# Hybrid transformer block: gated recurrence, attention, top-four mixture-of-experts feed-forward

A Trainium2 kernel in Tile, and a series of changes to it. Each change is traced through the code, then its result is given.

The kernel normalises and modulates 256 tokens of width 1024, projects them, runs a gated linear recurrence and attention side by side, merges both, and then applies 32 experts, four per token. Most projections split fp32 operands into a high and a low F32R part and add three matmuls in PSUM; ScalarE, VectorE and GpSimd evacuate, split and apply the pointwise steps. Weights stream through `ring`, 18 slots of one tag `w`, while PSUM is divided into three banks of tag `p` and five of tag `a`. The expert loop handles one expert of 64 slots per turn, with one place of double width, and conditional jobs at the end treat tokens that are still left over. Tile derives the semaphores from the reads and writes of each tile, and a tile waits at its first write until its tag has a free slot.

## The inputs

The reference program's inputs, by name, type and shape:

~~~text
x: float32 [1, 256, 1024]
c: float32 [1, 1024]
w_ada: float32 [1, 1024, 6144]
b_ada: float32 [1, 6144]
norm_pre_mix: float32 [1, 1024]
norm_post_mix: float32 [1, 1024]
norm_pre_ffn: float32 [1, 1024]
norm_post_ffn: float32 [1, 1024]
w_in: float32 [1, 1024, 5632]
b_in: float32 [1, 5632]
conv_w: float32 [1, 4, 1024]
conv_b: float32 [1, 1024]
rg_w_a: float32 [1, 16, 64, 64]
rg_b_a: float32 [1, 1024]
rg_w_x: float32 [1, 16, 64, 64]
rg_b_x: float32 [1, 1024]
rg_lambda: float32 [1, 1024]
attn_sinks: float32 [1, 16]
w_o_rnn: float32 [1, 1024, 1024]
w_o_attn: float32 [1, 1024, 1024]
w_out: float32 [1, 1024, 1024]
router_w: float32 [1, 1024, 32]
router_b: float32 [1, 32]
moe_w1: float32 [1, 32, 1024, 2048]
moe_b1: float32 [1, 32, 2048]
moe_w2: float32 [1, 32, 1024, 1024]
moe_b2: float32 [1, 32, 1024]
~~~

## The kernel

This version passes the check below. Parts that the changes do not touch are left out, as marked.

~~~python
import math
from contextlib import ExitStack
import concourse.bass as bass
import concourse.tile as tile
from concourse import mybir
from concourse._compat import with_exitstack
F32 = mybir.dt.float32
F32R = mybir.dt.float32r
I32 = mybir.dt.int32
AF = mybir.ActivationFunctionType
OP = mybir.AluOpType
AX = mybir.AxisListType
ENG = mybir.EngineType
P = 128
D = 1024
S = 256
KC = D // P
NH = 16
E = 32
CAP = 64
JOBS = 15
WIDE = 20
EPS = 1e-6
LIMIT = 7.0
ALPHA = 1.702
RING = 18
WARM = 5
KW = (2, 2, 1)
NEG = -1.0e30
PLAN = {0: ('', 'g0 s1'), 1: ('', 'h0 c1 s0 c0'), 2: ('A', 'g1 m1 A'), 3: ('R1 A M00 m0', 'h1 A R0 X00'), 4: ('d1 M01', 's3 X01'), 5: ('d0 M02', 'X02 E00 D0 A M10 A'), 6: ('', 'M11 N00 X10 M12'), 7: ('E01 s2 X11 N01', 'X12 T000 A'), 8: ('P00 T010', 'E10 c2 A T011'), 9: ('P01 m2', 'N10 c3 E11'), 10: ('', 'N11 D1 g3 q0 q1 S0 T100'), 11: ('P10 A T110', 'R2 T111 g2 m3'), 12: ('R3 P11', 'h2 A'), 13: ('S1', 'h3 d2 D2 d3 D3 A'), 14: ('', 'q2 S2 q3 y0 S3'), 15: ('A y2', ''), 16: ('y1', 'A'), 17: ('', 'A y3'), 19: ('', 'A A')}
ISSUE = {-1: 'wwaww', 0: 'aw', 2: 'w', 5: 'a', 8: 'aw', 11: 'w', 14: 'aa', 19: 'aw', 21: 'w', 22: 'aw', 28: 'w', 29: 'w', 31: 'w', 33: 'a', 36: 'aa', 37: 'aw', 42: 'w', 43: 'wawwa', 49: 'w', 50: 'w', 52: 'awa', 54: 'w', 60: 'w', 64: 'e', 69: 'ww', 71: 'e', 72: 'e', 74: 'e', 76: 'eee'}
BIG = 3.0e38
VEC = {}
_o = 0
for _n, _w in (("b_ada", 48), ("n_pre_mix", 8), ("n_post_mix", 8), ("n_pre_ffn", 8), ("n_post_ffn", 8),
               ("b_xr", 8), ("b_gr", 8), ("b_q", 8), ("b_k", 2), ("b_ga_r", 8), ("b_ga_a", 8),
               ("cw0", 8), ("cw1", 8), ("cw2", 8), ("cw3", 8), ("cb", 8), ("rba", 8), ("rbx", 8), ("lam", 8)):
    VEC[_n] = (_o, _w)
    _o += _w
NVEC = _o
ROWS = {"v": (0, 256), "sink": (256, 16), "rb": (272, 32)}
NROW = 304
@with_exitstack
def tile_hybrid_block(ctx: ExitStack, tc: tile.TileContext, x_in, c, vecs, rows, w_ada, w_g1, w_qk, w_v, w_gate,
                      w_bd, w_or, w_oa, w_o, w_router, w1, b1, w2, b2, out):
    nc = tc.nc
    consts = ctx.enter_context(tc.tile_pool(name="consts", bufs=1))
    big = ctx.enter_context(tc.tile_pool(name="big", bufs=1))
    ring = ctx.enter_context(tc.tile_pool(name="ring", bufs=RING))
    sm = ctx.enter_context(tc.tile_pool(name="sm", bufs=2))
    psum = ctx.enter_context(tc.tile_pool(name="psum", bufs=1, space=bass.MemoryType.PSUM))
    before_experts = ExitStack()
    tmp = before_experts.enter_context(tc.tile_pool(name="tmp", bufs=5))
    ctx.enter_context(tc.manual_schedule())
    def wtile(src, shape, queue=nc.sync):
        t = ring.tile([P] + list(shape), F32, name="w", tag="w")
        queue.dma_start(out=t, in_=src)
        return t
    def rtile(shape, name):
        return ring.tile([P] + list(shape), F32, name=name, tag="w")
    def t2(shape=(512,), parts=P, name="t2"):
        return tmp.tile([parts] + list(shape), F32, name=name, tag="t2")
    def bank(tag, shape=(512,), parts=P):
        return psum.tile([parts] + list(shape), F32, name="bank_" + tag, tag=tag, bufs={"p": 3, "a": 5}[tag])
    x = big.tile([P, 2, D], F32, name="x", tag="x")
# ... lines 66 to 70 left out
    wada = [ring.tile([P, 2, D], F32, name="w", tag="w")]
    for n in range(2):
        nc.sync.dma_start(out=wada[0][:, n], in_=w_ada[0, :, n])
    vec = tmp.tile([P, NVEC], F32, name="vec", bufs=1)
    nc.scalar.dma_start(out=vec, in_=vecs)
    def v(name, j=None):
        o, w = VEC[name]
        return vec[:, o:o + w] if j is None else vec[:, o + j:o + j + 1]
    small = consts.tile([P, 8], F32, name="small")
# ... lines 80 to 88 left out
    ident = consts.tile([P, P], F32, name="ident")
    nc.vector.tensor_scalar(ident, diff, 0.0, None, op0=OP.is_equal)
    iota = consts.tile([P, S], F32, name="iota")
# ... lines 92 to 105 left out
    lt = consts.tile([P, 4, 8], F32, name="lt")
    ada = consts.tile([P, 48], F32, name="ada")
    junk = rtile((2, D), "junk")
    nc.scalar.activation(junk[:, 0], x[:, 0], AF.Square, accum_out=ssq[:, 0:1])
    nc.vector.scalar_tensor_tensor(junk[:, 1], x[:, 1], 1.0, x[:, 1], op0=OP.mult, op1=OP.mult,
                                   accum_out=ssq[:, 1:2])
    def ada_dot(wt, n, j):
        nc.vector.scalar_tensor_tensor(wt[:, n], wt[:, n], 1.0, sc_, op0=OP.mult, op1=OP.mult,
                                       accum_out=ada[:, j:j + 1])
    rt = sm.tile([P, 2], F32, name="rs")
# ... lines 116 to 131 left out
    scb = consts.tile([P, KC], F32, name="scb")
    ada_dot(wada[0], 1, 8)
    o_, _ = VEC["b_ada"]
    nc.vector.tensor_scalar(scb, vec[:, o_ + 8:o_ + 16], 1.0, None, op0=OP.add)
    hT = {}
    am = consts.tile([P, 2, KC], F32, name="am")
    xr = big.tile([P, KC, S + 3], F32, name="xr", tag="A")
    nc.vector.memset(xr[:, :, 0:3], 0.0)
    def split(w, pool=True, mid=lambda: None):
        hi, lo = [ring.tile([P, 2 * D], F32R, name=n_, tag="w") for n_ in ("hi", "lo")]
        parts = []
        for h in range(2):
            c_ = slice(h * D, (h + 1) * D)
            nc.scalar.activation(hi[:, c_], w[:, c_], AF.Copy)
            if h == 0:
                mid()
            (nc.gpsimd if h and pool else nc.vector).tensor_tensor(lo[:, c_], w[:, c_], hi[:, c_], op=OP.subtract)
            parts.append((hi[:, c_], lo[:, c_]))
        return parts
    THREE = ((0, 0), (0, 1), (1, 0))
    def mm3(o, w, z, start, stop, **kw):
        for i, (m, n) in enumerate(THREE):
            nc.tensor.matmul(o, w[m], z[n], start=start and i == 0, stop=stop and i == 2, **kw)
    hTh = big.tile([P, KC, S], F32R, name="hTh", tag="h")
    hTl = ring.tile([P, KC, S], F32R, name="hTl", tag="w")
    def split_h(k):
        nc.scalar.activation(hTh[:, k], hT[k], AF.Copy)
        nc.vector.tensor_tensor(hTl[:, k], hT[k], hTh[:, k], op=OP.subtract)
    def lru_scales():
        z, q, p = lt[:, 0], lt[:, 1], lt[:, 2]
        nc.vector.tensor_scalar(q, z, 2.0, None, op0=OP.add)
        nc.vector.reciprocal(q, q)
        nc.vector.tensor_tensor(z, z, q, op=OP.mult)
        nc.vector.tensor_tensor(q, z, z, op=OP.mult)
        nc.vector.tensor_scalar(p, q, 1.0 / 17, None, op0=OP.mult)
        for n in (15, 13, 11, 9, 7, 5, 3):
            nc.vector.scalar_tensor_tensor(p, p, 1.0 / n, q, op0=OP.add, op1=OP.mult)
        nc.vector.scalar_tensor_tensor(p, p, 1.0, z, op0=OP.add, op1=OP.mult)
        nc.vector.tensor_scalar(q, v("lam"), -0.5, 0.0, op0=OP.mult, op1=OP.max)
        nc.vector.tensor_tensor(p, p, q, op=OP.add)
        nc.vector.tensor_scalar(lt[:, 3], p, -16.0, None, op0=OP.mult)
        nc.vector.tensor_scalar(z, p, 16.0, None, op0=OP.mult)
    g1b = [bank("p") for _ in range(3)] + [bank("a") for _ in range(5)]
    PLAIN = 1
    def g1(f):
        return g1b[f // 2][:, (f % 2) * S:(f % 2 + 1) * S]
    for k in range(KC):
        if k:
            wada.append(rtile((2, D), "w"))
            for n in range(2):
                nc.sync.dma_start(out=wada[k][:, n], in_=w_ada[k, :, n])
            ada_dot(wada[k], 0, k)
            ada_dot(wada[k], 1, 8 + k)
        wt = rtile((2048,), "w")
        for h in range(2):
            nc.sync.dma_start(out=wt[:, h * D:(h + 1) * D], in_=w_g1[k, :, h * D:(h + 1) * D])
        nc.vector.scalar_tensor_tensor(am[:, 0, k:k + 1], ada[:, 8 + k:9 + k], scb[:, k:k + 1], v("n_pre_mix", k),
                                       op0=OP.add, op1=OP.mult)
        nc.vector.tensor_tensor(am[:, 1, k:k + 1], ada[:, k:k + 1], vec[:, o_ + k:o_ + k + 1], op=OP.add)
        if k == 1:
            lru_scales()
        hT[k] = t2((S,), name="hT")
        nc.vector.tensor_scalar(hT[k], xnT[:, k], am[:, 0, k:k + 1], am[:, 1, k:k + 1], op0=OP.mult, op1=OP.add)
        if k < PLAIN:
            for f in range(16):
                nc.tensor.matmul(g1(f), wt[:, f * P:(f + 1) * P], hT[k], start=k == 0 and f % 2 == 0, stop=False,
                                 skip_group_check=True)
        else:
            whl = split(wt, mid=lambda: split_h(k))
            for h in range(2):
                for i, (m, n) in enumerate(THREE):
                    for f in range(8):
                        nc.tensor.matmul(g1(8 * h + f), whl[h][m][:, f * P:(f + 1) * P], (hTh, hTl)[n][:, k], start=False,
                                         stop=k == KC - 1 and i == 2, skip_group_check=True)
        if 4 <= k < 4 + PLAIN:
            split_h(k - 4)
    gr = big.tile([P, KC, S], F32, name="gr", tag="gr")
    qT = big.tile([P, KC, S], F32, name="qT", tag="q")
    kT = big.tile([P, 2, S], F32, name="kT", tag="k")
    vv = big.tile([P, 2, S], F32, name="vv", tag="v")
    nc.vector.tensor_scalar(v("b_q"), v("b_q"), 0.125, None, op0=OP.mult)
    nc.vector.tensor_scalar(v("b_ga_r"), v("b_ga_r"), 0.5, None, op0=OP.mult)
    nc.vector.tensor_scalar(v("b_ga_a"), v("b_ga_a"), 0.5, None, op0=OP.mult)
    def mm_pair(w, z, mid, late=False):
        b = bank("p", (2, S))
        turns = [(n, i, k) for n in range(2) for i in range(3) for k in range(KC)]
        if late:
            turns.sort(key=lambda t: t[2])
        for j, (n, i, k) in enumerate(turns):
            if j == 3 * KC:
                mid()
            m, l = THREE[i]
            nc.tensor.matmul(b[:, n], w[n][m][:, k * P:(k + 1) * P], z[l][:, k],
                             start=k == 0 and i == 0 and (n == 0 or not late), stop=k == KC - 1 and i == 2,
                             skip_group_check=True)
        return b
    def mm_v(w, z, mid):
        mid()
        b = bank("p", (2, S))
        for t in range(2):
            for k in range(KC):
                mm3(b[:, t], [u[:, k, t * P:(t + 1) * P] for u in z],
                    [u[:, k % 4 * S:(k % 4 + 1) * S] for u in w[k // 4]], k == 0, k == KC - 1)
        return b
    def ev_k(b):
        for n in range(2):
            nc.scalar.activation(kT[:, n], b[:, n], AF.Identity, bias=v("b_k", n))
    def ev_q(i, b):
        for n in range(2):
            f = 2 * i + n
            nc.scalar.activation(qT[:, f], b[:, n], AF.Identity, bias=v("b_q", f), scale=0.125)
    def ev_v(b):
        nc.vector.tensor_tensor(vv, b, row[:, None, 0:256].to_broadcast([P, 2, S]), op=OP.add)
    mgate = {}
    def ev_gate(i, b):
        if i % 4 == 0:
            mgate[i // 4] = big.tile([P, KC, S], F32, name="mgate", tag="A" if i >= 4 else "sgr")
        for n in range(2):
            f = 2 * (i % 4) + n
            nc.scalar.activation(mgate[i // 4][:, f], b[:, n], AF.Tanh, scale=0.5,
                                 bias=v("b_ga_r" if i >= 4 else "b_ga_a", f))
    late = {}
    def ada_run(j):
        for n in range(2):
            ada_dot(late[j], n, 2 * j + n)
    xcs, U = {}, {}
    def unit(u):
        if u not in U:
            t = rtile((4, 2, S), "rnn")
            U[u] = [t[:, i] for i in range(4)]
        return U[u]
    def conv_start(u):
        xc = xcs[u] = t2((2, S), name="xc")
        for n in range(2):
            f = 2 * u + n
            nc.scalar.activation(xc[:, n], xr[:, f, 0:S], AF.Identity, scale=v("cw0", f), bias=v("cb", f))
    def conv(u):
        xc = xcs[u]
        for n in range(2):
            f = 2 * u + n
            for w in range(1, 4):
                nc.vector.scalar_tensor_tensor(xc[:, n], xr[:, f, w:w + S], v(f"cw{w}", f), xc[:, n],
                                               op0=OP.mult, op1=OP.add)
# ... lines 275 to 284 left out
    def rnn_gates(u, bb):
        _, r_, i_, a_ = unit(u)
        for n in range(2):
            f = 2 * u + n
            nc.scalar.activation(r_[:, n], bb[0][:, n], AF.Sigmoid, bias=v("rba", f))
            nc.scalar.activation(i_[:, n], bb[1][:, n], AF.Sigmoid, bias=v("rbx", f))
        nc.gpsimd.tensor_tensor(i_, xcs[u], i_, op=OP.mult)
    def gelu(u):
        g = gr[:, 2 * u:2 * u + 2]
        z = unit(u)[0]
        nc.vector.tensor_tensor(z, g, g, op=OP.mult)
        nc.vector.tensor_scalar(z, z, 0.044715, 1.0, op0=OP.mult, op1=OP.add)
        nc.gpsimd.tensor_tensor(z, z, g, op=OP.mult)
    def gelu2(u):
        g, z = gr[:, 2 * u:2 * u + 2], unit(u)[0]
        nc.scalar.activation(z, z, AF.Sigmoid, scale=2.0 * math.sqrt(2.0 / math.pi))
        nc.gpsimd.tensor_tensor(g, z, g, op=OP.mult)
    def decay(u):
        y, r_, i_, a_ = U[u]
        for n in range(2):
            f = 2 * u + n
            nc.scalar.activation(a_[:, n], r_[:, n], AF.Exp, scale=lt[:, 3, f:f + 1])
            nc.scalar.activation(r_[:, n], r_[:, n], AF.Tanh, scale=lt[:, 0, f:f + 1])
    def decay2(u):
        y, r_, i_, a_ = U[u]
        z = t2((2, S))
        nc.vector.tensor_tensor(z, a_, a_, op=OP.mult)
        nc.vector.scalar_tensor_tensor(r_, z, 1.0, r_, op0=OP.add, op1=OP.mult)
    def mult_sqrt(u):
        nc.scalar.activation(U[u][1], U[u][1], AF.Sqrt)
# ... lines 315 to 323 left out
    def y_parts(u):
        c_ = slice(2 * u, 2 * u + 2)
        y = gr[:, c_]
        if not yr:
            yr.extend(ring.tile([P, KC, S], F32R, name="yr", tag="w") for _ in range(2))
        nc.scalar.activation(yr[0][:, c_], y, AF.Copy)
        nc.vector.tensor_tensor(yr[1][:, c_], y, yr[0][:, c_], op=OP.subtract)
    slopes = [2.0 ** (-8.0 * (h + 1) / NH) for h in range(NH)]
    STEPS = ((0, (0, 1, 2, 3)), (1, (0, 1)), (1, (2, 3)))
# ... lines 333 to 344 left out
    def att_tile(pr, half, blk, g0):
        i = 6 * pr + 3 * half + blk + g0 // 2
        while len(hold) <= i // 4:
            hold.append(rtile((4, 512), "att"))
        return hold[i // 4][:, i % 4].rearrange("p (g n) -> p g n", n=P * (blk + 1))
    def att_max(pr, st, bb):
        if st == 0:
            mxs[pr] = sm.tile([P, 2, 8], F32, name="mx")
# ... lines 353 to 362 left out
        if st == 2:
            skp = row[:, None, 256 + 8 * pr:264 + 8 * pr].to_broadcast([P, 2, 8])
            nms[pr], ess[pr], dens[pr] = [sm.tile([P, 2, 8], F32, name=n_) for n_ in ("nm", "es", "den")]
# ... lines 366 to 399 left out
    def att_apply(pr, blk):
# ... lines 401 to 406 left out
        if not ya:
            ya.append(big.tile([P, KC, S], F32R, name="ya", tag="q"))
            ya.append(ring.tile([P, KC, S], F32R, name="ya", tag="w"))
# ... lines 410 to 412 left out
    W = [w_qk[i] for i in range(5)] + [w_v] + [w_gate[i] for i in range(8)]
    W += [w_oa[i] for i in range(4)] + [w_or[i] for i in range(4)] + [w_o[i] for i in range(4)]
    NW = len(W)
# ... lines 416 to 430 left out
    late_work = []
    def step(i, ev, mid=lambda: None):
        issue(3 * i)
        if i + 1 < NW:
            whl[i + 1] = split(w_in_[i + 1], i < 24)
        for f in late_work:
            f()
        issue(3 * i + 1)
        z = (hTh, hTl) if i < 14 else ya if i < 18 else yr
        if i >= 22:
            late_work.clear()
            return
        b = mm_v(whl.pop(i), z, mid) if i == 5 else mm_pair(whl.pop(i), z, mid, i in (14, 18))
        late_work[:] = [lambda: ev(b)]
        issue(3 * i + 2)
    issue(-1)
    row = tmp.tile([P, NROW], F32, name="row", bufs=1)
    nc.sync.dma_start(out=cb, in_=w_bd)
    nc.sync.dma_start(out=row, in_=bass.AP(tensor=rows.tensor, offset=rows.offset, ap=[[0, P], [1, NROW]]))
    rw = tmp.tile([P, KC, E], F32, name="rw", bufs=1)
# ... lines 451 to 476 left out
    def merge_a(i, b):
        c_ = slice(2 * i, 2 * i + 2)
        nc.vector.scalar_tensor_tensor(mg[:, c_], mgate[0][:, c_], 1.0, b, op0=OP.add, op1=OP.mult)
    def merge_r(i, b):
        if not mgp:
            mgp.extend(big.tile([P, KC, S], F32R, name="mgp", tag=tag) for tag in ("sgr", "gr"))
# ... lines 483 to 491 left out
    for i in range(22):
        if i == 14:
            mg = big.tile([P, KC, S], F32, name="mg", tag="h")
# ... lines 495 to 506 left out
    def spread(dst, col):
        for i in range(2):
            b = bank("p")
            for n in range(4):
                k = 4 * i + n
                nc.tensor.transpose(b[:, n * P:(n + 1) * P], col[:, k:k + 1].to_broadcast([P, P]), ident)
            nc.scalar.activation(dst(i), b, AF.Copy)
    rws = big.tile([P, 2, D], F32, name="rws", tag="h")
    b2s = [big.tile([E, 512], F32, name="b2s", tag=tag) for tag in ("k", "v")]
    for i in range(2):
        nc.scalar.dma_start(out=b2s[i], in_=b2[:, i * 512:(i + 1) * 512])
    b1t, b1r = [t2() for _ in range(2)], consts.tile([P, 2, 512], F32R, name="b1r")
# ... lines 519 to 521 left out
    sel = consts.tile([P, 64], F32R, name="sel")
    nc.vector.tensor_tensor(sel, ident[:, 0:64], ident[:, 64:128], op=OP.add)
    sel2 = consts.tile([64, E], F32R, name="sel2")
    nc.vector.tensor_tensor(sel2, ident[:64, 0:E], ident[:64, E:2 * E], op=OP.add)
    slot = consts.tile([P, 2], F32, name="slot")
# ... lines 527 to 538 left out
    h2T = big.tile([P, 2, KC, P], F32, name="h2T", tag="A")
    lg = consts.tile([P, 2, E + 4], F32, name="lg")
    nc.gpsimd.memset(lg[:, :, E:], -BIG)
    top = consts.tile([P, 2, 8], F32, name="top")
    mk = consts.tile([P, 2, E + 4], F32, name="mk")
    gate = consts.tile([P, 2, E], F32, name="gate")
    gslot = consts.tile([P, 4], F32, name="gslot")
    mask = consts.tile([P, 2, E], F32, name="mask")
    pos = consts.tile([P, 2, E], F32, name="pos")
    sums = consts.tile([P, 2, 4], F32, name="sums")
    mixb = {(t, h): bank("a") for t in range(2) for h in range(2)}
    def halves(h):
        return slice(h * 512, (h + 1) * 512)
    def w_out(t, ks):
        for h in range(2):
            for k in ks:
                w = whl[22 + k // 2][k % 2]
                mm3(mixb[t, h], [m_[:, k, t * P:(t + 1) * P] for m_ in mgp], [w_[:, halves(h)] for w_ in w], k == 0,
                    k == KC - 1)
    def square(src, t, i):
        j = t2()
        nc.scalar.activation(j, src, AF.Square, accum_out=sums[:, t, i:i + 1])
    def first_half(t, i, e=EPS):
        part = sm.tile([P, 1], F32, name="part")
        nc.vector.tensor_scalar(part, sums[:, t, i:i + 1], 1.0 / D, e, op0=OP.mult, op1=OP.add)
        return part
    def rstd2(t, i, part=None):
        part = first_half(t, i) if part is None else part
        r = sm.tile([P, 1], F32, name="rs2")
        nc.scalar.activation(r, sums[:, t, i + 1:i + 2], AF.Sqrt, bias=part, scale=1.0 / D)
        nc.vector.reciprocal(r, r)
        return r
    def residual(t, mid=lambda: None):
        m = [t2() for _ in range(2)]
        for h in range(2):
# ... lines 574 to 588 left out
        return part
    def norm2(t, part, mid=lambda: None):
        mid()
        r = rstd2(t, 2, part)
        nc.vector.tensor_scalar(ht[:, t, halves(0)], ht[:, t, halves(0)], r, None, op0=OP.mult)
        nc.scalar.activation(ht[:, t, halves(1)], ht[:, t, halves(1)], AF.Copy, scale=r)
# ... lines 595 to 603 left out
    def shifts():
        b = bank("p", (E,))
        for k in range(KC):
            nc.tensor.matmul(b, sh2[:, k:k + 1].to_broadcast([P, P]), rw[:, k], start=k == 0, stop=k == KC - 1)
        nc.vector.tensor_tensor(row[:, 272:304], row[:, 272:304], b, op=OP.add)
    def logits(t):
        lb = bank("p", (E,))
        for k in range(KC):
            nc.tensor.matmul(lb, h2T[:, t, k], rw[:, k], start=k == 0, stop=k == KC - 1)
        return lb
    def choose(t, lb):
        nc.vector.tensor_tensor(lg[:, t, :E], lb, row[:, 272:304], op=OP.add)
        nc.vector.max(out=top[:, t], in_=lg[:, t, :E])
        nc.vector.memset(top[:, t, 4:8], -BIG)
        nc.vector.match_replace(out=mk[:, t], in_to_replace=top[:, t], in_values=lg[:, t], imm_value=BIG)
        nc.vector.tensor_scalar(mask[:, t], mk[:, t, :E], 1.0e38, None, op0=OP.is_ge)
# ... lines 620 to 626 left out
    def weigh():
        nc.vector.tensor_scalar(nv, top[:, :, 0], -1.0, None, op0=OP.mult)
        for t in range(2):
            nc.scalar.activation(gate[:, t], lg[:, t, :E], AF.Exp, bias=nv[:, t:t + 1])
        for t in range(2):
            nc.vector.scalar_tensor_tensor(gate[:, t], gate[:, t], 1.0, mask[:, t], op0=OP.mult, op1=OP.mult,
# ... lines 633 to 636 left out
    xgs = {}
    hts = []
    def split_tokens():
        hth = big.tile([P, 2, D], F32R, name="hth", tag="q")
        htl = ring.tile([P, 2, D], F32R, name="htl", tag="w")
        for t in range(2):
            nc.scalar.activation(hth[:, t], ht[:, t], AF.Copy)
            nc.gpsimd.tensor_tensor(htl[:, t], ht[:, t], hth[:, t], op=OP.subtract)
        hts.extend((hth, htl))
    def slots(b, t, out):
        nc.vector.tensor_tensor(out, iota[:, None, 0:CAP].to_broadcast([P, 4, CAP]),
                                (pos if b == b0 else posw)[:, t, 4 * b:4 * b + 4, None].to_broadcast([P, 4, CAP]), op=OP.is_equal)
    def gather(b, i, ts=range(2), ps=None):
        if b not in xgs:
            pms = t3("pm", (2, 4, CAP), F32R)
            for t in range(2):
                slots(b, t, pms[:, t])
            xgs[b] = (big.tile([P, KC, 4, CAP], F32, name="xg", tag="A" if b % 2 else "gr"), pms)
        xg, pms = xgs[b]
        if ps is None:
            ps = bank("p", (2, 4 * CAP))
        for n in range(2):
            f = 2 * i + n
            parts = hts or [ht]
            for t in ts:
                for j, z in enumerate(parts):
                    nc.tensor.matmul(ps[:, n], z[:, t, f * P:(f + 1) * P], pms[:, t].rearrange("p a b -> p (a b)"),
                                     start=t == 0 and n == 0 if len(ts) == 1 else t == 0 and j == 0,
                                     stop=t == 1 and j == len(parts) - 1, skip_group_check=len(ts) == 1)
        if ts[-1] == 1:
            for n in range(2):
                f = 2 * i + n
                nc.scalar.activation(xg[:, f].rearrange("p e s -> p (e s)"), ps[:, n], AF.Identity, bias=sh2[:, f:f + 1])
        return ps
    def gather_by(at, xg, tag):
        pms = t3(tag, (2, CAP), F32R)
        for t in range(2):
            nc.vector.tensor_scalar(pms[:, t], iota[:, :CAP], at[:, t:t + 1], None, op0=OP.is_equal)
        ps = bank("p", (KC, CAP))
        turns = [(f, t, z_) for f in range(KC) for t in range(2) for z_ in hts]
        for i, (f, t, z_) in enumerate(turns):
            nc.tensor.matmul(ps[:, f], z_[:, t, f * P:(f + 1) * P], pms[:, t], start=i == 0, stop=i == len(turns) - 1,
                             skip_group_check=True)
        nc.vector.tensor_tensor(xg, ps, sh2[:, :, None].to_broadcast([P, KC, CAP]), op=OP.add)
    def gather_more(e, xg):
        at = sm.tile([P, 2], F32, name="at")
        nc.vector.tensor_scalar(at, posw[:, :, e], float(CAP), None, op0=OP.subtract)
        gather_by(at, xg, "pm")
    for i in range(22, 26):
        step(i, None)
        if i < 24:
            for t in range(2):
                w_out(t, range(2 * i - 44, 2 * i - 42))
        if i == 22:
            shifts()
            spread(lambda i: rws[:, 0, halves(i)], gm)
        if i == 23:
            spread(lambda i: rws[:, 1, halves(i)], a2)
            nc.scalar.activation(warm, eps, AF.Sqrt)
    def keep_warm(n):
        for _ in range(n):
            nc.tensor.matmul(warm_b, ident, rws[:, 0, halves(0)], start=True, stop=True)
    b0 = order[0] // 4
    pm0 = t2((2, 4, CAP))
    w_out(0, range(4, 8))
    part = residual(0)
    norm2(0, part)
    w_out(1, range(4, 8))
    part = residual(1, lambda: turn_h2(0))
    warm_b = bank("a")
    keep_warm(KW[0])
    lb = logits(0)
    keep_warm(KW[1])
    norm2(1, part, lambda: choose(0, lb))
    number(0)
    slots(b0, 0, pm0[:, 0])
# ... lines 713 to 721 left out
    xgs[b0] = (big.tile([P, KC, 4, CAP], F32, name="xg", tag="A" if b0 % 2 else "gr"), pm0)
# ... lines 723 to 726 left out
    cnt = consts.tile([P, E], F32, name="cnt")
    nc.vector.tensor_copy(cnt, nb)
    jobs = consts.tile([P, 16], F32, name="jobs")
    job_e, job_4e, job_s = [consts.tile([P, 16], F32, name=n_) for n_ in ("job_e", "job_4e", "job_s")]
    job_i = consts.tile([1, 2, 16], I32, name="job_i")
    swap = consts.tile([P, 4, E], F32, name="swap")
    z, not_wide, tab, tab4 = [swap[:, i] for i in range(4)]
    tab_i = consts.tile([1, E], I32, name="tab_i")
    by = consts.tile([P, 4], F32, name="by")
    posw = consts.tile([P, 2, E], F32, name="posw")
    sel2w = consts.tile([64, E], F32R, name="sel2w")
    over = consts.tile([P, 1], F32, name="over")
# ... lines 739 to 748 left out
        def dot(a, b, out):
            nc.vector.scalar_tensor_tensor(junk[:a.shape[0]], a, 1.0, b, op0=OP.mult, op1=OP.mult, accum_out=out)
            nc.vector.tensor_scalar(out, out, -1.0, None, op0=OP.mult)
# ... lines 752 to 783 left out
    tmp2 = ctx.enter_context(tc.tile_pool(name="tmp2", bufs=1))
    def t3(tag, shape=(512,), dtype=F32):
        return tmp2.tile([P] + list(shape), dtype, name=tag, tag=tag, bufs=1)
    picks = {}
    def pick(e):
        picks[e] = tmp2.tile([P, 2, 2, CAP], F32R, name="pick", tag="pick", bufs=1)
        nc.gpsimd.tensor_copy(picks[e].rearrange("p a b s -> p (a b) s"),
                              sel[:, 4 * e % 64:4 * e % 64 + 4, None].to_broadcast([P, 4, CAP]))
    for_bias = consts.tile([P, 8], F32, name="for_bias")
    nc.gpsimd.iota(for_bias, pattern=[[CAP, 2], [-1, 4]], base=0, channel_multiplier=1,
                   allow_small_or_imprecise_dtypes=True)
    high = consts.tile([P, 2], F32, name="high")
# ... lines 796 to 801 left out
    def bias_by(four, picked=None):
        if picked is None:
            turn_of[0] += 1
            picked = big.tile([P, 8, CAP], F32R, name="pick", tag=("k", "v")[turn_of[0] % 2])
        nc.vector.tensor_scalar(picked, for_bias[:, :, None].to_broadcast([P, 8, CAP]), four, None, op0=OP.is_equal)
        return lambda i: [(picked[:, 4 * h + 2 * i:4 * h + 2 * i + 2], b1r[:, h]) for h in range(2)]
    def first(xk, w1t, bias, ks=range(KC), bb=None):
        bb = bb or (bank("a"), bank("a"))
        for k in ks:
            if k == KC - 1:
                for i, o in enumerate(bb):
                    hs = bias(i)
                    for j, (m, z) in enumerate(hs):
                        nc.tensor.matmul(o, m.rearrange("p a b -> p (a b)"), z, start=False, stop=False)
            for i, o in enumerate(bb):
                for q in range(2):
                    c0 = i * D + q * 512
                    nc.tensor.matmul(o[q * CAP:(q + 1) * CAP], xk(k), w1t[k][:, c0:c0 + 512], start=k == 0,
                                     stop=k == KC - 1)
        return bb
    def bias1(e):
        if e // 4 != b0:
            return bias_by(tab4[:, e:e + 1])
        pick(e)
        return lambda i: [(picks[e][:, i], b1r[:, e // 16])]
    def swiglu(bb, li=None):
        gl, s, li = t3("gl"), t3("ys"), t3("li") if li is None else li
        nc.vector.tensor_scalar(gl, bb[0], LIMIT, None, op0=OP.min)
        nc.scalar.activation(s, gl, AF.Sigmoid, scale=ALPHA)
        nc.vector.tensor_scalar(li, bb[1], LIMIT, -LIMIT, op0=OP.min, op1=OP.max)
        nc.vector.scalar_tensor_tensor(li, li, 1.0, gl, op0=OP.add, op1=OP.mult)
        nc.vector.tensor_tensor(li, li, s, op=OP.mult)
        return li
    def turned(li):
        n = li.shape[-1] // P
        ps = bank("p", (n, P))
        for j in range(n):
            nc.tensor.transpose(ps[:, j], li[:, j * P:(j + 1) * P], ident)
        return ps
    def turn(li, aT):
        nc.scalar.activation(aT, turned(li), AF.Copy)
    def second(aT, w2t, ks=range(KC), y=None):
        y = y or bank("a")
        for k in ks:
            for q in range(2):
                nc.tensor.matmul(y[q * CAP:(q + 1) * CAP], aT[:, k % 4, k // 4 * CAP:(k // 4 + 1) * CAP],
                                 w2t[k // 2][:, k % 2, q * 512:(q + 1) * 512], start=k == 0, stop=k == KC - 1)
        return y
    def gated(y, G):
        hi, lo = [tmp2.tile([P, 512], F32R, name="ys", tag=tag, bufs=1) for tag in ("ys", "gl")]
        nc.scalar.activation(hi, y, AF.Copy, scale=G[1])
        nc.vector.scalar_tensor_tensor(lo, y, G[1], hi, op0=OP.mult, op1=OP.subtract)
        return hi, lo
    def combine(G, ys, ts=range(2)):
        for t in ts:
            b = [bank("p") for _ in range(2)]
            for i in (1, 0):
                for q in range(2):
                    qs = slice(q * CAP, (q + 1) * CAP)
                    nc.tensor.matmul(b[q], G[0][qs, t * P:(t + 1) * P], ys[i][qs], start=i == 1, stop=i == 0)
            for q in range(2):
                d = ff[:, t, halves(q)]
                nc.vector.tensor_tensor(d, d, b[q], op=OP.add)
    bt = consts.tile([64, 2, S], F32R, name="bt")
    def rows_turned():
        ps = bank("p", (2, S), 64)
        for i, z in enumerate((pos, gate)):
            for t in range(2):
                z2 = t3("gl", (2, E))
                nc.vector.tensor_copy(z2, z[:, t, None, :].to_broadcast([P, 2, E]))
                nc.tensor.transpose(ps[:, i, t * P:(t + 1) * P], z2.rearrange("p a b -> p (a b)"), ident)
        gT = t3("pm", (S,))
        nc.vector.tensor_copy(gT[:E], ps[:E, 1])
        nc.scalar.activation(bt, ps, AF.Copy)
        nc.vector.tensor_tensor(bt[E:, 1], ps[E:, 1], bt[E:, 1], op=OP.subtract)
        nc.vector.tensor_scalar(bt[E:, 0], ps[E:, 0], 0.0, None, op0=OP.mult)
        return gT
    def spots0(row_of, i=0, G=None, first_slot=None):
        ps = bank("p", (2, S))
        nc.tensor.matmul(ps, row_of.to_broadcast([64, P]), bt, start=True, stop=True)
        if G is None:
            G = tmp2.tile([P, S], F32R, name="G", tag="G", bufs=1)
        g = gslot[:, i:i + 1]
        if first_slot is None:
            nc.vector.tensor_scalar(G, ps[:, 0], slot[:, 0:1], None, op0=OP.is_equal)
        else:
            nc.vector.tensor_scalar(G, ps[:, 0], first_slot, slot[:, 0:1], op0=OP.subtract, op1=OP.is_equal)
        nc.vector.scalar_tensor_tensor(t3("pg", (S,)), G, 1.0, ps[:, 1], op0=OP.mult, op1=OP.mult,
                                       accum_out=g)
        return G, g
    def bias2(gT):
        for t in range(2):
            for h in range(2):
                b = bank("p")
                nc.tensor.matmul(b, gT[:E, t * P:(t + 1) * P], b2s[h], start=True, stop=True)
                nc.scalar.activation(ff[:, t, halves(h)], b, AF.Copy)
    def by_place(e, w, form):
        if e // 4 == b0:
            return lambda k: w[e, k]
        f = nc.values_load(tab_i[:, e:e + 1], engines=[ENG.SP], min_val=0, max_val=E - 1,
                           skip_runtime_bounds_check_because="a permutation of the experts")
        return lambda k: w[bass.ds(f, 1), k].rearrange(form)
    def w1_load(e, spaces=()):
        ts, src = w1_first if e == order[0] else [], by_place(e, w1, "o p f -> (o p) f")
        for k in range(len(ts), KC):
            if k < KC - len(spaces):
                ts.append(wtile(src(k), (2 * D,)))
            else:
                t = big.tile([P, 2 * D], F32, name="w", tag=spaces[k - KC])
                nc.sync.dma_start(out=t, in_=src(k))
                ts.append(t)
        return ts
    def w2_load(e):
        src = by_place(e, w2, "o p a f -> (o p) a f")
        ts = [wtile(src(k), (2, D)) for k in range(3 if e == order[-1] else 4)]
        if e == order[-1]:
            ts.append(rtile((2, D), "w"))
            for i in range(2):
                nc.sync.dma_start(out=ts[3][:, i], in_=src(3)[:, i])
        return ts
    act, w1ts, w2ts = {}, {}, {}
    e = order[0]
    w1ts[e] = w1_load(e)
    bb = None
    xk = lambda e: lambda k: xgs[e // 4][0][:, k, e % 4]
    gather(b0, 1, (1,), pss[1])
    b1_ = bias1(e)
    bb = first(xk(e), w1ts[e], b1_, range(0, 2))
    gather(b0, 2, (1,), pss[2])
    bb = first(xk(e), w1ts[e], b1_, range(2, 4), bb)
    gather(b0, 3, (1,), pss[3])
    bb = first(xk(e), w1ts[e], b1_, range(4, 8), bb)
    weigh()
    act[e] = swiglu(bb)
    rest = lambda: None
    for n in range(1, E - 1):
        p_, e = order[n - 1], order[n]
        if n == 1:
            gT = rows_turned()
# ... lines 941 to 945 left out
        wide1, wide2 = n == WIDE, n == WIDE + 1
        bb = first(xk(e), w1ts[e], b1_, range(0, 1))
        rest()
        if n == E - 2:
            bb = first(xk(e), w1ts[e], b1_, range(1, 4), bb)
            tail = rtile((2048,), "tail")
            gfr = tail[:, :D].rearrange("p (a b) -> p a b", a=2)
            spread(lambda i: gfr[:, i], gf)
            Gt = tmp2.tile([P, 2, S], F32R, name="G", tag="pm", bufs=1)
            Gs = [spots0(sel2w[:, f:f + 1], 2 + i, Gt[:, i]) for i, f in enumerate(order[-2:])]
            aT_p = tail[:, D:D + 512].rearrange("p (a b) -> p a b", a=4)
            bb = first(xk(e), w1ts[e], b1_, range(4, 8), bb)
        elif wide1:
            more_bb = first(lambda k: more_x[:, k], w1ts[e], b1_, range(0, 1))
            for k in range(1, KC):
                bb = first(xk(e), w1ts[e], b1_, (k,), bb)
                more_bb = first(lambda k: more_x[:, k], w1ts[e], b1_, (k,), more_bb)
        else:
            bb = first(xk(e), w1ts[e], b1_, range(1, 8), bb)
        w2ts[p_] = w2_load(p_)
        aT = t3("aT", (4, P))
        turn(act[p_], aT)
        if wide2:
            turn(more_act, more_aT)
        row_of = sel2[:, p_:p_ + 1] if p_ // 4 == b0 else sel2w[:, p_:p_ + 1]
        G = spots0(row_of)
        if wide2:
            more_G = spots0(row_of, 1, tmp2.tile([P, S], F32R, name="G", tag="pick", bufs=1), over)
# ... lines 974 to 976 left out
        if n == 1:
            ff = big.tile([P, 2, D], F32, name="ff", tag="h")
            bias2(gT)
        if wide2:
            y = more_y = None
            for k in range(KC):
                y, more_y = second(aT, w2ts[p_], (k,), y), second(more_aT, w2ts[p_], (k,), more_y)
            combine(more_G, gated(more_y, more_G))
        else:
            y = second(aT, w2ts[p_])
        ys = gated(y, G)
        if n < E - 4:
            for i in (0, 1) if n == 1 else (n % 4,):
                gather(order[n - n % 4 + 4] // 4, i)
        if n == E - 2:
            turn(act[e], aT_p)
        if n == WIDE - 1:
            more = big.tile([P, 3, 512], F32, name="more", tag="sgr")
            more_x, more_act, more_aT = more[:, 0].rearrange("p (a b) -> p a b", a=KC), more[:, 1], \
                more[:, 2].rearrange("p (a b) -> p a b", a=4)
            gather_more(order[WIDE], more_x)
        combine(G, ys, ts=(0,))
        rest = lambda G=G, ys=ys: combine(G, ys, ts=(1,))
    p_, e = order[-2:]
    w1ts[e], w2ts[p_], w2ts[e] = w1_load(e), w2_load(p_), w2_load(e)
    b1_ = bias1(e)
    bb = first(xk(e), w1ts[e], b1_, range(0, 1))
    rest()
    bb = first(xk(e), w1ts[e], b1_, range(1, 8), bb)
    working = [ENG.PE, ENG.Activation, ENG.DVE, ENG.Pool]
    job_pick = big.tile([P, 8, CAP], F32R, name="pick", tag="k" if turn_of[0] % 2 else "v")
    job_b = [bank("a") for _ in range(3)]
    job_w = [rtile((2 * D,), "w") for _ in range(KC)]
    def job(j):
        e = nc.values_load(job_i[:, 1, j:j + 1], engines=[ENG.Pool], min_val=0, max_val=E - 1,
                           skip_runtime_bounds_check_because="limited to the last expert")
        w1t, w2t = job_w, [t_.rearrange("p (a f) -> p a f", a=2) for t_ in job_w[:4]]
        for k in range(KC):
            nc.gpsimd.dma_start(out=w1t[k], in_=w1[bass.ds(e, 1), k].rearrange("o p f -> (o p) f"))
        eq, at = t3("pg", (E,)), sm.tile([P, 2], F32, name="at")
        nc.vector.tensor_scalar(eq, iota[:, :E], job_e[:, j:j + 1], None, op0=OP.is_equal)
        for t in range(2):
            nc.vector.scalar_tensor_tensor(t3("li", (E,)), eq, 1.0, pos[:, t], op0=OP.mult, op1=OP.mult,
                                           accum_out=at[:, t:t + 1])
        nc.vector.tensor_scalar(at, at, job_s[:, j:j + 1], None, op0=OP.subtract)
        xg = t3("aT", (KC, CAP))
        gather_by(at, xg, "gl")
        row_of = sm.tile([64, 1], F32R, name="row_of")
        nc.vector.tensor_scalar(row_of, high[:64, 0:1], job_e[:64, j:j + 1], None, op0=OP.is_equal)
        bias = bias_by(job_4e[:, j:j + 1], job_pick)
        bb = first(lambda k: xg[:, k], w1t, bias, bb=job_b[:2])
        for k in range(4):
            nc.gpsimd.dma_start(out=w2t[k], in_=w2[bass.ds(e, 1), k].rearrange("o p a f -> (o p) a f"))
        aT = t3("aT", (4, P))
        turn(swiglu(bb), aT)
        G = spots0(row_of, first_slot=job_s[:, j:j + 1])
        combine(G, gated(second(aT, w2t, y=job_b[2]), G))
    def left(j):
        return nc.values_load(job_i[:, 0, j:j + 1], engines=working, min_val=0, max_val=3 * E,
                              skip_runtime_bounds_check_because="the rank of a pair")
    with tc.If(left(0) > 0):
        job(0)
        for j in range(1, JOBS):
            with tc.If(left(j) > 0):
                job(j)
    act[e] = swiglu(bb)
    nc.scalar.activation(warm, eps, AF.Sqrt)
    y = second(aT_p, w2ts[p_], range(0, 2), bank("p"))
    aT_e = t3("aT", (4, P))
    turn(act[e], aT_e)
    y = second(aT_p, w2ts[p_], range(2, 4), y)
    fb = {(t, h): bank("a") for t in range(2) for h in range(2)}
    for (t, h), b in fb.items():
        nc.tensor.matmul(b, ident, ff[:, t, halves(h)], start=True, stop=False, skip_group_check=True)
    def combine_last(G, ys, stop):
        for i, t, h in ((0, 0, 0), (0, 0, 1), (0, 1, 0), (1, 0, 0), (1, 0, 1), (0, 1, 1), (1, 1, 0), (1, 1, 1)):
            qs = slice(h * CAP, (h + 1) * CAP)
            nc.tensor.matmul(fb[t, h], G[0][qs, t * P:(t + 1) * P], ys[i][qs], start=False, stop=stop and i == 1,
                             skip_group_check=True)
    ys = gated(second(aT_p, w2ts[p_], range(4, 8), y), Gs[0])
    y = second(aT_e, w2ts[e], range(0, 2), bank("p"))
    combine_last(Gs[0], ys, False)
    combine_last(Gs[1], gated(second(aT_e, w2ts[e], range(2, 8), y), Gs[1]), True)
    os, junk = [rtile((2, 2, 512), n_) for n_ in ("os", "junk")]
    def out_square(t, h):
        nc.scalar.activation(junk[:, t, h], fb[t, h], AF.Square, accum_out=sums[:, t, h:h + 1])
    def out_gain(t, h):
        nc.vector.tensor_tensor(os[:, t, h], fb[t, h], gfr[:, h], op=OP.mult)
    def out_add(t, h, r, vector=True):
        o = os[:, t, h]
        if vector:
            nc.vector.scalar_tensor_tensor(o, o, r, x[:, t, halves(h)], op0=OP.mult, op1=OP.add)
        else:
            nc.scalar.activation(o, o, AF.Copy, scale=r)
            nc.gpsimd.tensor_tensor(o, o, x[:, t, halves(h)], op=OP.add)
        (nc.sync if vector else nc.scalar).dma_start(out=out[t * P:(t + 1) * P, halves(h)], in_=o)
    out_square(0, 0)
    out_gain(0, 1)
# ... lines 1075 to 1088 left out
def kernel(**inputs):
# ... lines 1090 to 1093 left out
    def cols(z):
        return z.reshape(-1, P).T
# ... lines 1096 to 1105 left out
    def pairs(w):
        n = w.shape[1] // 256
        return w.reshape(KC, P, n, 2, P).transpose(2, 1, 3, 0, 4)
# ... lines 1109 to 1140 left out
    args = [nc.dram_tensor(k, z.shape, F32, kind="ExternalInput").ap() for k, z in arrays.items()]
    args.append(nc.dram_tensor("out_0_dram", (S, D), F32, kind="ExternalOutput").ap())
# ... lines 1143 to 1147 left out
~~~

## The check

Each version is built for the chip and then run in the instruction-level simulator with its race detector on. The run must end, and the outputs must be finite and agree with the reference within bounds. A version can fail by a data race (a PSUM bank conflict among them), a semaphore race, a deadlock, NaN or inf, wrong values, a read of memory that it has not written, or a refusal by the build. The simulator fills memory that was never written with NaN and refuses most reads of bytes that still belong to an earlier tile. Tile gives a tile its slot at its first write; tiles of one tag take their slots in the order in which the code first writes them, while other ready work may be reordered; a deadlock over slots is found when the kernel is built.

## Change 1, to the kernel above

~~~diff
--- before.py
+++ after.py
@@ -912,12 +912,11 @@
                 ts.append(t)
         return ts
     def w2_load(e):
-        src = by_place(e, w2, "o p a f -> (o p) a f")
-        ts = [wtile(src(k), (2, D)) for k in range(3 if e == order[-1] else 4)]
+        ts = [wtile(w2[e, k], (2, D)) for k in range(3 if e == order[-1] else 4)]
         if e == order[-1]:
             ts.append(rtile((2, D), "w"))
             for i in range(2):
-                nc.sync.dma_start(out=ts[3][:, i], in_=src(3)[:, i])
+                nc.sync.dma_start(out=ts[3][:, i], in_=w2[e, 3, :, i])
         return ts
     act, w1ts, w2ts = {}, {}, {}
     e = order[0]
~~~

The change makes `w2_load` index `w2` with the build-time number `e` in place of the source that `by_place` returns, including for the last expert's half-tile loads. Two things are to be checked: whether the `w2` rows loaded for each `e` belong to the same expert as the `w1` rows that `w1_load` fetches, and whether `w2[e, k]` and `w2[e, 3, :, i]` match the shapes of their destination tiles.

`w1_load` goes through `by_place(e, w1, "o p f -> (o p) f")`. For the four places with `e // 4 == b0` that function returns `w[e, k]`. For the other 28 it loads `f` from `tab_i[:, e:e+1]` at run time, "a permutation of the experts", and returns `w[bass.ds(f, 1), k]`.

The rest of a place's work follows that table: `bias1` passes `tab4[:, e:e+1]`, `slots` compares with `posw`, and the scatter row is `sel2w[:, p_:p_ + 1]`. So `first` and `swiglu` yield the activations of expert `f`, and `second` multiplies them by `w2ts[p_]`, which now holds the rows of expert `e`. Only `order[WIDE]` gets `gather_more`, and the table is there to bring another expert to that place; every moved expert's tokens mix two experts' matrices.

The shapes agree. With `o` equal to 1, `src(k)` has axes p, a, f, and so has `w2[e, k]`, matching [P, 2, D]; `w2[e, 3, :, i]` is [P, D], like `ts[3][:, i]`. Nothing is refused, and the mixed products reach `ff` as finite, wrong numbers.

Verdict: it gives wrong values.

Result: the version gave wrong values.

~~~text
output 0 (1, 256, 1024): relative error 3.416e-01 (under 2e-2 is asked for); farthest at (0, 6, 148): 5.3620734214782715 for -10.295639038085938
~~~

## Change 2, to the kernel above

~~~diff
--- before.py
+++ after.py
@@ -1004,9 +1004,16 @@
     rest()
     bb = first(xk(e), w1ts[e], b1_, range(1, 8), bb)
     working = [ENG.PE, ENG.Activation, ENG.DVE, ENG.Pool]
-    job_pick = big.tile([P, 8, CAP], F32R, name="pick", tag="k" if turn_of[0] % 2 else "v")
-    job_b = [bank("a") for _ in range(3)]
     job_w = [rtile((2 * D,), "w") for _ in range(KC)]
+    for_bias = consts.tile([P, 8], F32, name="for_bias")
+    nc.gpsimd.iota(for_bias, pattern=[[CAP, 2], [-1, 4]], base=0, channel_multiplier=1,
+                   allow_small_or_imprecise_dtypes=True)
+    high = consts.tile([P, 2], F32, name="high")
+    nc.gpsimd.iota(high[:, 0:1], pattern=[[0, 1]], base=0, channel_multiplier=1, allow_small_or_imprecise_dtypes=True)
+    nc.vector.tensor_scalar(high[:, 1:2], high[:, 0:1], float(CAP), -float(CAP), op0=OP.is_ge, op1=OP.mult)
+    nc.vector.tensor_scalar(for_bias, for_bias, high[:, 1:2], None, op0=OP.add)
+    nc.vector.tensor_scalar(high[:, 1:2], high[:, 0:1], float(E), -float(E), op0=OP.is_ge, op1=OP.mult)
+    nc.vector.tensor_tensor(high[:, 0:1], high[:, 0:1], high[:, 1:2], op=OP.add)
     def job(j):
         e = nc.values_load(job_i[:, 1, j:j + 1], engines=[ENG.Pool], min_val=0, max_val=E - 1,
                            skip_runtime_bounds_check_because="limited to the last expert")
@@ -1019,26 +1026,37 @@
             nc.vector.scalar_tensor_tensor(t3("li", (E,)), eq, 1.0, pos[:, t], op0=OP.mult, op1=OP.mult,
                                            accum_out=at[:, t:t + 1])
         nc.vector.tensor_scalar(at, at, job_s[:, j:j + 1], None, op0=OP.subtract)
+        pms = t3("gl", (2, CAP), F32R)
+        for t in range(2):
+            nc.vector.tensor_scalar(pms[:, t], iota[:, :CAP], at[:, t:t + 1], None, op0=OP.is_equal)
+        ps = bank("p", (KC, CAP))
+        turns = [(f, t, z) for f in range(KC) for t in range(2) for z in hts]
+        for i, (f, t, z) in enumerate(turns):
+            nc.tensor.matmul(ps[:, f], z[:, t, f * P:(f + 1) * P], pms[:, t], start=i == 0, stop=i == len(turns) - 1,
+                             skip_group_check=True)
         xg = t3("aT", (KC, CAP))
-        gather_by(at, xg, "gl")
+        nc.vector.tensor_tensor(xg, ps, sh2[:, :, None].to_broadcast([P, KC, CAP]), op=OP.add)
         row_of = sm.tile([64, 1], F32R, name="row_of")
         nc.vector.tensor_scalar(row_of, high[:64, 0:1], job_e[:64, j:j + 1], None, op0=OP.is_equal)
-        bias = bias_by(job_4e[:, j:j + 1], job_pick)
-        bb = first(lambda k: xg[:, k], w1t, bias, bb=job_b[:2])
+        picked = t3("gl", (8, CAP), F32R)
+        nc.vector.tensor_scalar(picked, for_bias[:, :, None].to_broadcast([P, 8, CAP]), job_4e[:, j:j + 1], None,
+                                op0=OP.is_equal)
+        bias = lambda i: [(picked[:, 4 * h + 2 * i:4 * h + 2 * i + 2], b1r[:, h]) for h in range(2)]
+        bb = first(lambda k: xg[:, k], w1t, bias)
         for k in range(4):
             nc.gpsimd.dma_start(out=w2t[k], in_=w2[bass.ds(e, 1), k].rearrange("o p a f -> (o p) a f"))
         aT = t3("aT", (4, P))
         turn(swiglu(bb), aT)
         G = spots0(row_of, first_slot=job_s[:, j:j + 1])
-        combine(G, gated(second(aT, w2t, y=job_b[2]), G))
-    def left(j):
-        return nc.values_load(job_i[:, 0, j:j + 1], engines=working, min_val=0, max_val=3 * E,
+        combine(G, gated(second(aT, w2t), G))
+    def do_jobs(j):
+        left = nc.values_load(job_i[:, 0, j:j + 1], engines=working, min_val=0, max_val=3 * E,
                               skip_runtime_bounds_check_because="the rank of a pair")
-    with tc.If(left(0) > 0):
-        job(0)
-        for j in range(1, JOBS):
-            with tc.If(left(j) > 0):
-                job(j)
+        with tc.If(left > 0):
+            job(j)
+            if j + 1 < JOBS:
+                do_jobs(j + 1)
+    do_jobs(0)
     act[e] = swiglu(bb)
     nc.scalar.activation(warm, eps, AF.Sqrt)
     y = second(aT_p, w2ts[p_], range(0, 2), bank("p"))
~~~

The change nests the job conditionals through `do_jobs`, builds `for_bias` and `high` again before the jobs, and gives each job its own `picked` and PSUM banks instead of `job_pick` and `job_b`. Two things are to be checked: whether tag `a` has banks for each job while the outer `bb` awaits `swiglu`, and whether the new `for_bias` and `high` get their `consts` slots after the earlier tiles' last readers.

Tag `a` has five banks. The `first` ahead of the jobs fills two of them, the outer `bb`, whose reader is `act[e] = swiglu(bb)`, printed after `do_jobs(0)`. Three are free. Inside `job`, `first` now takes two `bank("a")` and `second` one, and `do_jobs` nests 15 jobs within one outer `tc.If(left > 0)`: 45 tiles of tag `a`.

A conditional is scheduled as one unit and starts only with as many free slots as its body uses. Its 45 tiles spread over all five slots, so it waits for the two under `bb`. Those are released by `swiglu(bb)`, whose first write is `gl`, a tag with one slot. The jobs' `pms` and `picked` carry tag `gl` and come earlier in the code, so that write follows the block. The block waits for `bb`, `bb` for `swiglu`, `swiglu` for the block.

The `consts` slots close no circle: the last `bias_by` reader of the earlier `for_bias` stands in `b1_ = bias1(e)`, before the rebuild, and `job` reads the new `for_bias` and the new `high`.

Verdict: it deadlocks.

Result: the version deadlocked.

~~~text
DeadlockException: Deadlock detected!
Tile bank_a_7566 (needed by I-7504, BassTileConditionalBlock from kernel.py::1055) is waiting for a slot of tag 'a' of pool 'psum' (bufs=5); only 2 of that tag's slots are held (by bank_a_7436, bank_a_7437), but this control-flow block can't start until as many are free as its body uses.
If the tiles on a line above must be live at the same time, raise bufs= for their tag or give some of them another tag.
  line 1161, in kernel: with tile.TileContext(nc) as tc:
~~~

## Change 3, to the kernel above

~~~diff
--- before.py
+++ after.py
@@ -175,36 +175,45 @@
     PLAIN = 1
     def g1(f):
         return g1b[f // 2][:, (f % 2) * S:(f % 2 + 1) * S]
-    for k in range(KC):
-        if k:
+    def low_h(k):
+        nc.vector.tensor_tensor(hTl[:, k], hT[k], hTh[:, k], op=OP.subtract)
+    whl = {}
+    for k in range(KC + 1):
+        if 0 < k < KC:
             wada.append(rtile((2, D), "w"))
             for n in range(2):
                 nc.sync.dma_start(out=wada[k][:, n], in_=w_ada[k, :, n])
             ada_dot(wada[k], 0, k)
-            ada_dot(wada[k], 1, 8 + k)
-        wt = rtile((2048,), "w")
-        for h in range(2):
-            nc.sync.dma_start(out=wt[:, h * D:(h + 1) * D], in_=w_g1[k, :, h * D:(h + 1) * D])
-        nc.vector.scalar_tensor_tensor(am[:, 0, k:k + 1], ada[:, 8 + k:9 + k], scb[:, k:k + 1], v("n_pre_mix", k),
-                                       op0=OP.add, op1=OP.mult)
-        nc.vector.tensor_tensor(am[:, 1, k:k + 1], ada[:, k:k + 1], vec[:, o_ + k:o_ + k + 1], op=OP.add)
-        if k == 1:
-            lru_scales()
-        hT[k] = t2((S,), name="hT")
-        nc.vector.tensor_scalar(hT[k], xnT[:, k], am[:, 0, k:k + 1], am[:, 1, k:k + 1], op0=OP.mult, op1=OP.add)
-        if k < PLAIN:
-            for f in range(16):
-                nc.tensor.matmul(g1(f), wt[:, f * P:(f + 1) * P], hT[k], start=k == 0 and f % 2 == 0, stop=False,
-                                 skip_group_check=True)
-        else:
-            whl = split(wt, mid=lambda: split_h(k))
+        if k > PLAIN:
+            low_h(k - 1)
+        if k < KC:
+            if k:
+                ada_dot(wada[k], 1, 8 + k)
+            wt = rtile((2048,), "w")
             for h in range(2):
-                for i, (m, n) in enumerate(THREE):
-                    for f in range(8):
-                        nc.tensor.matmul(g1(8 * h + f), whl[h][m][:, f * P:(f + 1) * P], (hTh, hTl)[n][:, k], start=False,
-                                         stop=k == KC - 1 and i == 2, skip_group_check=True)
-        if 4 <= k < 4 + PLAIN:
-            split_h(k - 4)
+                nc.sync.dma_start(out=wt[:, h * D:(h + 1) * D], in_=w_g1[k, :, h * D:(h + 1) * D])
+            nc.vector.scalar_tensor_tensor(am[:, 0, k:k + 1], ada[:, 8 + k:9 + k], scb[:, k:k + 1], v("n_pre_mix", k),
+                                           op0=OP.add, op1=OP.mult)
+            nc.vector.tensor_tensor(am[:, 1, k:k + 1], ada[:, k:k + 1], vec[:, o_ + k:o_ + k + 1], op=OP.add)
+            if k == 1:
+                lru_scales()
+            hT[k] = t2((S,), name="hT")
+            nc.vector.tensor_scalar(hT[k], xnT[:, k], am[:, 0, k:k + 1], am[:, 1, k:k + 1], op0=OP.mult, op1=OP.add)
+            whl[k] = split(wt, (nc.gpsimd, nc.gpsimd)) if k >= PLAIN else wt
+            nc.scalar.activation(hTh[:, k], hT[k], AF.Copy)
+        if k:
+            m_ = k - 1
+            w_ = whl.pop(m_)
+            if m_ < PLAIN:
+                for f in range(16):
+                    nc.tensor.matmul(g1(f), w_[:, f * P:(f + 1) * P], hT[m_], start=m_ == 0 and f % 2 == 0, stop=False,
+                                     skip_group_check=True)
+                low_h(m_)
+            else:
+                for m, n in THREE:
+                    for f in range(16):
+                        nc.tensor.matmul(g1(f), w_[f // 8][m][:, f % 8 * P:(f % 8 + 1) * P], (hTh, hTl)[n][:, m_],
+                                         start=False, stop=m_ == KC - 1 and m == 1, skip_group_check=True)
     gr = big.tile([P, KC, S], F32, name="gr", tag="gr")
     qT = big.tile([P, KC, S], F32, name="qT", tag="q")
     kT = big.tile([P, 2, S], F32, name="kT", tag="k")
~~~

The change delays the `g1` matmuls of each `k` by one iteration, moves the `hTl` subtraction into `low_h`, and passes a tuple as the `pool` argument of `split`. Two things are to be checked: whether every `hTl[:, k]` is written from a still-held `hT[k]` before a matmul reads it, and whether the `ring` slots of tag `w` suffice with the `hi` and `lo` tiles of two iterations live.

Iteration `k` writes `hT[k]` and `hTh[:, k]`; `low_h(k)` follows in iteration `k + 1`. For 1 to 7 it is `low_h(k - 1)`, ahead of the matmuls of `m_ = k - 1` that read `hTl[:, m_]`. For 0 it is `low_h(m_)`, after plain matmuls that read `hT[m_]` and no `hTl`. The range runs to `KC + 1`, so index 7 is served at `k` = 8. Each `hT` lives for two iterations: two of five `t2` slots.

`split` only tests its second argument in `nc.gpsimd if h and pool else nc.vector`. A non-empty tuple is true, so half 0 goes to VectorE and half 1 to GpSimd. At its fullest, an iteration holds `hi` and `lo` of `k - 1`, `wada[k]`, `wt`, `hi` and `lo` of `k`, `hTl`, and the earlier tiles of `sc_` and `xnT`: nine of 18 slots. `hTl` and the two earlier tiles stay, `hi` and `lo` of `k` pass on to the next iteration, and the other four have their last readers ahead of the next iteration's tiles in the code.

The sums stay whole. The Trainium skill's page "PSUM — Partial Sum Buffer" says a first matmul clears the bits of its whole bank; `f % 2 == 0` does so once per bank, and `m == 1` marks the last of three products.

Verdict: it passes the check.

Result: the version passed the check.

## Change 4, to the kernel above

~~~diff
--- before.py
+++ after.py
@@ -18,7 +18,7 @@
 NH = 16
 E = 32
 CAP = 64
-JOBS = 15
+JOBS = 1
 WIDE = 20
 EPS = 1e-6
 LIMIT = 7.0
@@ -668,8 +668,8 @@
                 f = 2 * i + n
                 nc.scalar.activation(xg[:, f].rearrange("p e s -> p (e s)"), ps[:, n], AF.Identity, bias=sh2[:, f:f + 1])
         return ps
-    def gather_by(at, xg, tag):
-        pms = t3(tag, (2, CAP), F32R)
+    def gather_by(at, xg):
+        pms = t3("gl", (2, CAP), F32R)
         for t in range(2):
             nc.vector.tensor_scalar(pms[:, t], iota[:, :CAP], at[:, t:t + 1], None, op0=OP.is_equal)
         ps = bank("p", (KC, CAP))
@@ -681,7 +681,7 @@
     def gather_more(e, xg):
         at = sm.tile([P, 2], F32, name="at")
         nc.vector.tensor_scalar(at, posw[:, :, e], float(CAP), None, op0=OP.subtract)
-        gather_by(at, xg, "pm")
+        gather_by(at, xg)
     for i in range(22, 26):
         step(i, None)
         if i < 24:
@@ -1020,7 +1020,7 @@
                                            accum_out=at[:, t:t + 1])
         nc.vector.tensor_scalar(at, at, job_s[:, j:j + 1], None, op0=OP.subtract)
         xg = t3("aT", (KC, CAP))
-        gather_by(at, xg, "gl")
+        gather_by(at, xg)
         row_of = sm.tile([64, 1], F32R, name="row_of")
         nc.vector.tensor_scalar(row_of, high[:64, 0:1], job_e[:64, j:j + 1], None, op0=OP.is_equal)
         bias = bias_by(job_4e[:, j:j + 1], job_pick)
~~~

The change sets `JOBS` to 1 and makes `gather_by` always place `pms` under tag `gl`, where `gather_more` formerly passed `pm`. Two things are to be checked: whether the `gl` slot can be free when `gather_more` writes `pms` between `gated` and the `combine` calls that read `ys`, and whether one job covers every token that the `order` loop leaves over in the checked inputs.

At `n == WIDE - 1` the code runs `ys = gated(y, G)`, then `gather_more(order[WIDE], more_x)`, then `combine(G, ys, ts=(0,))`. `gated` puts `lo` under tag `gl` of `tmp2`, with `bufs=1`. `lo` is `ys[1]`, read by that `combine` and again by `rest`, which the next iteration calls. So when `gather_by` first writes `pms` under `gl`, the only slot is held.

Neither read can go first. `gather_by` takes `ps = bank("p", (KC, CAP))`, whose first write is a matmul that reads `pms`. `combine` takes its banks from tag `p` too, later in the code, and tiles of one tag are first written in code order. `pms` waits for `lo` to be released, `lo` for the matmuls of `combine`, their banks for `ps`, and `ps` for `pms`. Weight loads for later experts then pile up behind full `ring` slots.

With `JOBS = 1`, `range(1, JOBS)` is empty, so one leftover group of up to 64 tokens is served. That is a matter of values at run time, and the circle over `gl` already stops the build.

Verdict: it deadlocks.

Result: the version deadlocked.

~~~text
DeadlockException: Deadlock detected!
Tile gl_5719 (needed by I-5720, InstTensorScalarPtr from kernel.py::674) is waiting for a slot of tag 'gl' (without tag= or offset=, a tile's tag is its name) of pool 'tmp2' (bufs=1); all of that tag's slots are held by ys_5702.
Tile w_5965 (needed by I-5966, InstDMACopy from kernel.py::57) is waiting for a slot of tag 'w' (without tag= or offset=, a tile's tag is its name) of pool 'ring' (bufs=18); all of that tag's slots are held by htl_3026, w_5767, w_5769, w_5771, w_5773, w_5775, w_5777, w_5779, w_5781, w_5872, w_5874, w_5876, w_5878, w_5955, w_5957, w_5959, w_5961, w_5963.
If the tiles on a line above must be live at the same time, raise bufs= for their tag or give some of them another tag.
  line 1143, in kernel: with tile.TileContext(nc) as tc:
~~~
